# A change to a kernel

A Trainium2 kernel in raw Bass. Each change is traced through the code before it is run; then its result is given, and at the end why.

## The inputs

From the reference program:

~~~python
D_MODEL = 1024
BATCH = 1
SEQ = 256
DEPTH = 1
PLE_DIM = 256
CHUNK = 128
A_GROUPS = 8
A_GROUP_DIM = D_MODEL // A_GROUPS
A_WIDTH = A_GROUPS * A_GROUP_DIM
B_HEADS = 8
B_QK_DIM = 64
B_V_DIM = 2 * B_QK_DIM
B_QK_WIDTH = B_HEADS * 2 * B_QK_DIM
B_WIDTH = B_HEADS * B_V_DIM
Q_BLOCK = 128
ROPE_THETA = 10000.0
LN_EPS = 1e-5
RMS_EPS = 1e-5
DEEPNORM_ALPHA = (2 * DEPTH) ** 0.25
DEEPNORM_BETA = (8 * DEPTH) ** -0.25
IN_SIZES = (A_WIDTH, A_WIDTH, A_WIDTH, B_QK_WIDTH, B_QK_WIDTH, B_WIDTH, B_WIDTH, D_MODEL, D_MODEL)
IN_WIDTH = sum(IN_SIZES)
IN_OFFSETS = tuple(int(o) for o in np.cumsum(IN_SIZES)[:-1])
B_V_OFFSET = 3 * A_WIDTH + 2 * B_QK_WIDTH
MLA_HEADS = 8
MLA_Q_LORA = 256
MLA_KV_LORA = 128
MLA_NOPE = 64
MLA_ROPE = 32
MLA_V = 64
MLA_QK = MLA_NOPE + MLA_ROPE
MLA_WIDTH = MLA_HEADS * MLA_V
FOX_HEADS = 8
FOX_HEAD_DIM = 64
FOX_WIDTH = FOX_HEADS * FOX_HEAD_DIM
IN_COLS = MLA_Q_LORA + MLA_KV_LORA + MLA_ROPE + 3 * FOX_WIDTH + FOX_HEADS + 2 * D_MODEL
def setup_inputs(seed=0):
    out = dict(first_inputs(seed))
    for name, value in second_inputs(seed + 1).items():
        if name != "x":
            out[name + "_2"] = value
    return out
def setup_inputs(seed=0):
    import zlib
    import numpy as np
    out = dict(_drawn_inputs(seed))
    spreads = {}
    factors = {'a_ln_g': 5.131,
     'a_ln_b': 5.83,
     'a_b_s': 2.785,
     'b_lam_k1': 8.0,
     'b_lam_q2': 8.0,
     'b_subln_g': 6.486,
     'g_mix_norm_2': 3.579,
     'g_q_lat_2': 8.0,
     'g_kv_lat_2': 6.692,
     'g_final_2': 7.84,
     'g_ffn_norm_2': 2.908}
    for name, (base, spread) in spreads.items():
        noise = np.random.default_rng([zlib.crc32(name.encode()), seed]).standard_normal(out[name].shape)
        drawn = base * np.exp(spread * noise) if base else spread * noise
        out[name] = __import__('jax').numpy.asarray(drawn.astype(out[name].dtype))
    for name, factor in factors.items():
        out[name] = (out[name] * factor).astype(out[name].dtype)
    return out
~~~

## The kernel

This version passes the check below. Parts that the changes do not touch are left out, as marked.

~~~python
from contextlib import ExitStack
import concourse.bass as bass
from concourse import mybir
F32 = mybir.dt.float32
I32 = mybir.dt.int32
F32R = mybir.dt.float32r
ALU = mybir.AluOpType
ACT = mybir.ActivationFunctionType
AX = mybir.AxisListType
NS = 5
NH = 6
NE = 9
NP = 32
UNITS = [(0,)] + [(2 * q + 1, 2 * q + 2) for q in range(13)] + [(27,), (28,), (29,), (30,), (31,)]
# ... lines 15 to 24 left out
    def wait_ge(self, sem, v):
        if self.met.get(sem.name, 0) < v:
            self.met[sem.name] = v
            self.e.wait_ge(sem, v)
class Events:
    def __init__(self, sem, names=()):
        self.sem, self.n, self.at = sem, 0, {}
# ... lines 32 to 35 left out
        self.at[name] = self.n
# ... lines 37 to 53 left out
def two_blocks(nc, D, out):
    ctx = ExitStack()
    with ctx:
# ... lines 57 to 61 left out
        def place(name, shape, dt=F32, at=None):
            n = 4
            for q in shape[1:]:
                n *= q
            off = pos[0] if at is None else at
            if at is None:
                pos[0] += -(-n // 32) * 32
            return nc.alloc_sbuf_tensor_at(name, shape, dt, offset=base + off)
# ... lines 70 to 87 left out
        gbuf_at = pos[0]
# ... lines 89 to 99 left out
        X1 = pos[0]
# ... lines 101 to 113 left out
        att = place("att", [128, 2, 768])
# ... lines 115 to 121 left out
        K = 1024
        ring2 = place("ring2", [128, 3, 2048], at=X0)
        assert X0 + 13 * 8192 <= X1
        MR, HL, XL = X0 + 40 * K, X0 + 48 * K, X0 + 88 * K
        ht3 = place("ht3", [128, 8, 256], at=gbuf_at)
        h3hl = place("h3hl", [128, 2, 2, 1024], F32R, at=HL)
        xe = place("xe", [128, 8, 512], at=XL)
        yy = place("yy", [128, 2, 1024], F32R, at=HL + 16 * K)
# ... lines 130 to 136 stand in the diff
        gtt = place("gtt", [128, 2, 2, 64], at=X1 + 57 * K)
        pp = [place("pp0", [128, 8 * CAP], F32R, at=stri_at), place("pp1", [128, 8 * CAP], F32R, at=brd_at)]
        slots_all = place("slots_all", [128, (X1 + 90 * K - gbuf_at) // 4], at=gbuf_at)
        shT = place("shT", [128, 2, 256], at=rt_at)
# ... lines 141 to 146 stand in the diff
        hb = place("hb", [128, 256], at=HL + 12 * K)
        xp = place("xp", [128, 2, 1024], at=HL + 16 * K)
        shb = place("shb", [128, 8, 320], at=XL)
        fb = place("fb", [128, 2, 1024], at=XL)
        bt = place("bt", [128, 2, 512], at=HL + 12 * K)
        junk = place("junk", [128, 2, 1024], at=HL + 4 * K)
# ... lines 153 to 159 left out
        def half(c):
            return slice(512 * c, 512 * c + 512)
        def tok(m):
            return slice(128 * m, 128 * m + 128)
# ... lines 164 to 182 left out
        GATES, SLOTS, SLOT = gbuf, cols[:, 67:69], cols[:, 69:70]
# ... lines 184 to 275 left out
        place_at = [X1 + 32 * K, X1 + 58 * K, X1 + 16 * K, ring_pair(nloads - 5), X0 + 32 * K, ring_pair(nloads - 2),
                    X0 + 72 * K, X1, X1 + 74 * K]
        assert len(place_at) == NE and (nloads - 3) % NS == NS - 1 and (nloads - 2) % NS == 0
# ... lines 279 to 285 stand in the diff
        for i in range(NP):
            load2(("g", i), D["w_exp_gate_2"][i])
            load2(("u", i), D["w_exp_up_2"][i])
# ... lines 289 to 293 left out
        def at_place(a, n):
            a = (a - gbuf_at) // 4
# ... lines 296 to 307 left out
        xt_in = [sem(f"xt_in{q}") for q in range(4)]
# ... lines 309 to 322 left out
        sel_set, gt_set, rk_set, cnt_set, silu_a, sh_v, pick, gate_set, sh_pe, comb, th_g, two_set = (sem(n) for n in (
            "sel_set", "gt_set", "rk_set", "cnt_set", "silu_a", "sh_v", "pick", "gate_set", "sh_pe", "comb", "th_g", "two_set"))
# ... lines 325 to 328 left out
        unit_of = {i: u for u, pairs in enumerate(UNITS) for i in pairs}
        first_of_unit = {pairs[0]: u for u, pairs in enumerate(UNITS)}
# ... lines 331 to 336 stand in the diff
            return 2 * u + 2
        def row_gate(u, m):
            return gslot[:, 2 * (u % 4) + m:2 * (u % 4) + m + 1]
        def quarters(i):
            return [(slice(32 * t, 32 * t + 32), (t + swapped(i)) % 2) for t in range(4)]
        def gated_y(i, c):
            return 2 * (i - NG) + c + 1
        def y_of(i):
            return yz if i == NP - 2 else yy
# ... lines 346 to 357 left out
        pe_aux, aux_a, aux_v, aux_p = (Events(sem(n)) for n in ("pe_aux", "aux_a", "aux_v", "aux_p"))
        aux_names, bank_no, last_in, was_in = [], {}, {}, {}
        def aux(name, by, at=None):
            pe_aux.add(name)
            {"v": aux_v, "a": aux_a, "p": aux_p}[by].add(name)
            bank_no[name] = at if at is not None else 4 + len(aux_names) % 4
            was_in[name] = last_in.get(bank_no[name])
            last_in[bank_no[name]] = name
            aux_names.append(name)
        def read(name):
            ev = next(q for q in (aux_v, aux_a, aux_p) if name in q.at)
            return ev.sem, ev.at[name]
# ... lines 370 to 402 left out
        PAIRS_IN = {"fv": ((), ((0, 0),)), "g0": (((0, 1),), ((0, 2),)), "g1": (((0, 3),), ((0, 4),)),
# ... lines 404 to 474 left out
        for j in range(1, NP + 1):
# ... lines 476 to 485 left out
            if j == NP - 1:
                aux(("h", j), "a", 3)
# ... lines 488 to 494 stand in the diff
                aux(("p", first_of_unit[j + 1]), "p", 0)
        def bank(name):
            return PS[bank_no[name]]
# ... lines 498 to 500 left out
        th = Events(sem("th"))
        for name, groups in (("yaT", (0, 4)), ("ybT", (0, 4)), ("mT", (0, 4)), ("hT", (0, 4)), ("ofT", (0,)),
                             ("omT", (0,)), ("mT2", (0, 4)), ("h3", (0, 4))):
# ... lines 504 to 510 stand in the diff
        def pair_of(name, m, j0, q):
            L, k0 = PAIR_TO[name]
            return L[:, q, k0 + j0:k0 + j0 + 4, tok(m)]
# ... lines 514 to 577 left out
        def ov_scalar(e):
            e.wait_ge(comb, COMB)
            e.wait_ge(aux_v.sem, aux_v.n)
# ... lines 581 to 588 left out
        def ov_vector(e):
            e.wait_ge(comb, COMB)
            e.wait_ge(aux_a.sem, aux_a.n)
            for m in range(2):
                for c in range(2):
                    e.tensor_copy(fb[:, m, half(c)], PS[4 + 2 * m + c][:, :]).then_inc(ov_bank, 1)
# ... lines 595 to 616 left out
        def _(e):
# ... lines 618 to 636 left out
            def emptied(i):
# ... lines 638 to 640 left out
                elif i == 0:
                    w.wait_ge(pe_aux.sem, pe_aux.at[("o2", 7)])
# ... lines 643 to 666 left out
            for i, (kind, parts) in enumerate(loads):
# ... lines 668 to 671 left out
                if i < 2:
                    src = parts[0][2]
                    for q, s in enumerate((halves_in[i], slot_sem[i])):
                        k = 2 * i + q
                        e.dma_start(XTF[:, 2 * k:2 * k + 2, :], D["xT"][:, 2 * k:2 * k + 2]).then_inc(xt_in[k], 16)
# ... lines 677 to 689 left out
            for m in range(2):
                for j0 in (0, 4):
                    w.wait_ge(*read(("h3T", m, j0)))
# ... lines 693 to 705 left out
            w.wait_ge(comb, COMB)
            w.wait_ge(aux_v.sem, aux_v.n)
            w.wait_ge(aux_a.sem, aux_a.n)
            over(e, many, ov_sync)
            for m in range(2):
                w.wait_ge(res_v, m + 1)
                e.dma_start(out[tok(m), half(1)], fb[:, m, half(1)]).then_inc(outs[0], 16)
        @block.gpsimd
# ... lines 714 to 721 stand in the diff
                v, s, n = mring[:, q % 2, half(k % 2)], cond[:, k:k + 1], 15 * (q // 4) + 2 * k
                w.wait_ge(mod_in[q % 2], 16 * (q // 2 + 1))
                if k == 0:
# ... lines 725 to 765 left out
            w.wait_ge(*read(("mod", 11)))
# ... lines 767 to 791 left out
        def _(e):
# ... lines 793 to 798 left out
            def take(name):
                if was_in_bank(name):
                    w.wait_ge(*read(was_in_bank(name)))
# ... lines 802 to 804 left out
            def wait_read(*names):
                for name in names:
                    w.wait_ge(*read(name))
# ... lines 808 to 854 left out
            def project(lead, L, ready, at={}):
                for name in names_of[lead]:
                    for c in MOD_SUM.get(name, ()):
                        mod_sum(c)
                four = len(blocks[lead]) == 4
                for s, (_, halves) in enumerate(steps_of[lead]):
                    for g, m in halves:
                        w.wait_ge(hi, g + 1)
                        hi_g, lo_g = hi_of(g), pieces[g][3]
                        name, n = block_of[g]
                        o = PS[bank_of[name] + m][:, 0:pieces[g][2]]
                        if n == 0 and two_before[name]:
                            w.wait_ge(*evacuated(two_before[name], m))
                        for k in range(2):
                            kk = 2 * n + k
                            ready(m, kk)
                            mm(o, L[:, 0, kk, tok(m)], hi_g[:, k, :], kk == 0, False)
                            mm(o, L[:, 1, kk, tok(m)], hi_g[:, k, :], False, False)
                        w.wait_ge(lo, g + 1)
                        for k in range(2):
                            kk = 2 * n + k
                            x = mm(o, L[:, 0, kk, tok(m)], lo_g[:, k, :], False, kk == 2 * len(blocks[name]) - 1)
                        x.then_inc(pe_w, 1)
                    if s == 1 and four:
                        between(lead, 0)
                    if s in at:
                        at[s]()
                between(lead, 1 if four else 0)
# ... lines 883 to 1132 left out
            def onto(n, l, r, stop, opened=False, start=False):
                return e.matmul(PS[n][:, :], l, r, start=start, stop=stop, skip_group_check=not opened)
            def combine(i, m):
# ... lines 1136 to 1143 left out
                for c in range(2):
                    for q in range(2):
                        x = onto(4 + 2 * m + c, ppt[:, u % 4, tok(m)], y_of(i)[:, q, half(c)], i >= NG - 1 and q == 1,
                                 i < NG, i == 0 and q == 0)
                x.then_inc(comb, 1)
            def combine_unit(u):
                for i in UNITS[u]:
# ... lines 1151 to 1157 stand in the diff
                for c in range(2):
                    wait_read(("p", u), ("d", i, c))
                    for m in range(2):
                        for q in range(2):
                            x = onto(4 + 2 * m + c, ppt[:, u % 4, tok(m)], yy[:, q, half(c)], q == 1)
                        x.then_inc(comb, 1)
            def shared_down():
# ... lines 1165 to 1170 left out
                x.then_inc(sh_pe, 1)
# ... lines 1172 to 1191 left out
            def combine_both(i):
                if grouped(i):
                    if i in last_of_unit:
                        combine_unit(last_of_unit[i])
                    return
                for m in range(2):
                    combine(i, m)
# ... lines 1199 to 1210 left out
            for j in range(1, NP - 1):
                if j > 1:
                    turn_h(j - 1)
                    gate_up(j)
                else:
# ... lines 1216 to 1225 stand in the diff
                        gather(j // 4 + 1)
                    turn_next_p(j)
                    down(j - 1)
            turn_h(NP - 2)
            gate_up(NP - 1)
            combine_both(NP - 3)
# ... lines 1232 to 1234 left out
            combine_both(NP - 2)
            combine_last(NP - 1)
            w.wait_ge(aux_v.sem, aux_v.n)
# ... lines 1238 to 1241 left out
        def _(e):
            w = Waits(e)
            side = Side()
            def act(o, i, f, **kw):
                return e.activation(o, i, f, **kw)
            def done(name, m):
                w.wait_ge(pe_w, pe_at[(blocks[name][-1], m)])
            def aux_done(name):
                w.wait_ge(pe_aux.sem, pe_aux.at[name])
# ... lines 1251 to 1281 left out
            def head_norm():
                w.wait_ge(*read(("o", 7)))
# ... lines 1284 to 1304 left out
            def weights_of_head(s):
                if 1 <= s < 9:
# ... lines 1307 to 1310 left out
                    act(att[:, h % 2, 0:384], bank(("t", h))[:, 0:384], ACT.Copy).then_inc(aux_a.sem, 1)
# ... lines 1312 to 1321 left out
                    act(att[:, (n - 1) % 2, 384:768], bank(("t2", n - 1, 1))[:, 0:384], ACT.Copy).then_inc(aux_a.sem, 1)
# ... lines 1323 to 1330 left out
            def project(name, dst=None, f=ACT.Copy, pre=None, at={}):
                four = len(blocks[name]) == 4
                for n, (t, _) in enumerate(steps_of[name]):
                    for g in ready_with[t]:
                        i, view, *_ = pieces[g]
                        if g < 4:
                            w.wait_ge(xt_in[g], 16)
                            act(L0[:, 0, 2 * g:2 * g + 2, :], XTF[:, 2 * g:2 * g + 2, :], ACT.Copy).then_inc(x_hi, 1)
                        w.wait_ge(*((halves_in[i], 16) if g in (0, 2) else (slot_sem[i % NS], slot_at[i])))
                        if g >= NH:
                            w.wait_ge(pe_w, both(g - NH))
                        act(hi_of(g), view, ACT.Copy).then_inc(hi, 1)
                        if g > 3:
                            side.step(STEPS)
                    if n == 1 and four:
                        for h in HEADS_IN.get(name, ()):
                            weights_of_head(h)
                        for n0, q in pairs_in(name, 0):
                            weights_of_pair(n0, q)
                    if n == 2 and four:
                        for h in HEADS_IN.get(name, ()):
                            probs_of_head(h)
                        for n0, q in pairs_in(name, 0):
                            probs_of_pair(n0, q)
                    if n in at:
                        at[n]()
                if dst:
                    keep(name, dst, f, pre)
                for n0, q in pairs_in(name, 1 if four else 0):
                    weights_of_pair(n0, q)
                    probs_of_pair(n0, q)
            def turned(name, dst, width=128, pre=None, groups=(0, 4)):
                for j0 in groups:
# ... lines 1364 to 1366 left out
                    act(dst[0:width, j0:j0 + 4, tok(1)],
                        bank((name, 1, j0))[0:width, :].rearrange("p (j t) -> p j t", j=4), ACT.Copy).then_inc(aux_a.sem, 1)
            def rounded(name, groups=(0, 4), tokens=(0, 1)):
                for j0 in groups:
                    for m in tokens:
                        aux_done((name, m, j0))
                        act(pair_of(name, m, j0, 0), bank((name, m, j0))[:, :].rearrange("p (j t) -> p j t", j=4),
                            ACT.Copy).then_inc(th.sem, 1)
# ... lines 1375 to 1408 left out
            act(pL[:, 0], p_raw[:, :, :], ACT.Copy).then_inc(p_hi, 1)
# ... lines 1410 to 1415 left out
            project("bb0", at={9: lambda: rounded("mT", tokens=(0,))})
            def ln_square(m):
# ... lines 1418 to 1423 stand in the diff
                w.wait_ge(x2_set, 2 * m + c + 1)
                act(GA[:, m, half(c)], R[:, m, half(c)], ACT.Square,
# ... lines 1426 to 1429 left out
            def h_round(m, j0):
                tmp = rt[:, j0 // 4, :].rearrange("p (j t) -> p j t", j=4)
                if (m, j0) != (0, 0):
# ... lines 1433 to 1436 left out
                    for j in range(4):
                        x = act(tmp[:, j, :], bank(("hT", m, j0))[:, 128 * j:128 * j + 128], ACT.Identity,
                                scale=Am[:, j0 + j:j0 + j + 1], bias=modcol[:, 0, j0 + j:j0 + j + 1])
                    x.then_inc(aux_a.sem, 1)
                w.wait_ge(*read(("hT", m, j0)))
                act(pair_of("hT", m, j0, 0), tmp, ACT.Copy).then_inc(th.sem, 1)
            def first_rows():
                rounded("mT", tokens=(1,))
                act(st[:, 255:256], ones[:, 0:1], ACT.Sqrt)
            def first_squares():
                square(0, 0)
                square(0, 1)
# ... lines 1449 to 1455 stand in the diff
            square(1, 1)
            square_root(1)
# ... lines 1458 to 1463 left out
            def fox(name, buf):
                project(name)
                done(name, 1)
                act(heads(buf, 1, 66)[:, :, 0:64], PS[bank_of[name] + 1][:, :].rearrange("p (h d) -> p h d", d=64),
                    ACT.Copy).then_inc(ev_a.sem, 1)
# ... lines 1469 to 1471 left out
            act(FT, FT, ACT.Exp, scale=-1.0).then_inc(own_a, 1)
# ... lines 1473 to 1476 left out
            def middle():
                for c in range(2):
                    aux_done(("qu", c, 1))
                    act(QU[:, 1, 384 * c:384 * c + 384], bank(("qu", c, 1))[:, 0:384], ACT.Copy).then_inc(aux_a.sem, 1)
                for c in range(2):
# ... lines 1482 to 1484 left out
                    act(heads(V2, 1, 64)[:, 4 * c:4 * c + 4, :], s[:, :, 64:128], ACT.Copy).then_inc(aux_a.sem, 1)
# ... lines 1486 to 1506 left out
            def h3_shift(m):
                w.wait_ge(gate_out, 16)
                aux_done(("h3T", m, 4))
                for j in range(4, 8):
                    x = act(ht3[:, j, tok(m)], bank(("h3T", m, 4))[:, 128 * (j - 4):128 * (j - 4) + 128], ACT.Identity,
                            scale=Af[:, j:j + 1], bias=modcol[:, 2, j:j + 1])
# ... lines 1513 to 1519 left out
            def h3_high(m):
                for j0 in (0, 4):
                    aux_done(("h3", m, j0))
                    act(h3hl[:, 0, m, 128 * j0:128 * j0 + 512], bank(("h3", m, j0))[:, :], ACT.Copy).then_inc(th.sem, 1)
# ... lines 1524 to 1540 left out
            def turned_ranks():
                aux_done("rT")
                act(rgt[:, 0, :], bank("rT")[:, 0:256], ACT.Copy).then_inc(aux_a.sem, 1)
            def turned_gates():
                aux_done("gT")
                act(rgt[:, 1, :], bank("gT")[:, 0:256], ACT.Copy).then_inc(th_g, 1)
            def turned_shared():
                aux_done("sT")
                act(shT[:, :, :], bank("sT")[:, :].rearrange("p (m n) -> p m n", m=2), ACT.Copy).then_inc(aux_a.sem, 1)
            def gathered(g, ks=range(0, 8, 2)):
                if g:
                    aux_done(("gu", 4 * g - 1))
                for k in ks:
                    aux_done(("g", g, k))
                    act(xe[:, k, :], bank(("g", g, k))[:, :], ACT.Copy).then_inc(aux_a.sem, 1)
# ... lines 1556 to 1563 left out
            def turned_h(i, dst):
# ... lines 1565 to 1567 left out
                act(dst, bank(("h", i))[:, 0:256], ACT.Copy).then_inc(aux_a.sem, 1)
            def high(i, c):
                u = unit_of[i]
                if i < NG:
                    aux_done(("d", i, c))
                    w.wait_ge(*read(("p", u)))
                    if i:
                        w.wait_ge(comb, combined(u - 1))
                    act(y_of(i)[:, 0, half(c)], bank(("d", i, c))[:, :], ACT.Copy, scale=row_gate(u, 0)).then_inc(th.sem, 1)
                else:
                    w.wait_ge(gated_v, gated_y(i, c))
                    act(y_of(i)[:, 0, half(c)], plain_y(i)[:, 1, half(c)], ACT.Copy).then_inc(th.sem, 1)
            def rows_left(i):
                u = unit_of[i]
                aux_done(("d", i, 0))
                w.wait_ge(*read(("p", u)))
                w.wait_ge(comb, combined(u - 1))
# ... lines 1585 to 1590 stand in the diff
                silu(j)
                if j == 1:
                    turned_shared()
                if j == NP - 1:
# ... lines 1595 to 1601 stand in the diff
                    high(j - 1, 1)
                if j == 4:
                    w.wait_ge(cnt_set, 1)
# ... lines 1605 to 1609 left out
            def square3(c, m):
                w.wait_ge(comb, 2 * NU - 2 + 2 * c + m + 1)
# ... lines 1612 to 1624 left out
            for m in range(2):
                w.wait_ge(root_v, 3 + m)
                w.wait_ge(fin_v, m + 1)
                act(fb[:, m, half(0)], fb[:, m, half(0)], ACT.Copy, scale=st[:, 70 + m:71 + m]).then_inc(res_a, 1)
                w.wait_ge(res_a, m + 1)
                e.dma_start(out[tok(m), half(0)], fb[:, m, half(0)]).then_inc(outs[1], 16)
# ... lines 1631 to 1633 left out
        def _(e):
# ... lines 1635 to 1639 left out
            def tsc(o, a, s1, s2, op0, op1):
                return e.tensor_scalar(o, a, s1, s2, op0, op1) if op1 is not None else e.tensor_scalar(o, a, s1, None, op0)
            def stt(o, a, s, b, op0, op1):
                return e.scalar_tensor_tensor(out=o, in0=a, scalar=s, in1=b, op0=op0, op1=op1)
# ... lines 1644 to 1650 left out
            def aux_done(name):
                w.wait_ge(pe_aux.sem, pe_aux.at[name])
# ... lines 1653 to 1770 left out
            def mod_sum(c):
# ... lines 1772 to 1784 left out
                x.then_inc(aux_v.sem, 1)
# ... lines 1786 to 1798 left out
            def maxes_of_head(s):
                if s >= 2:
# ... lines 1801 to 1803 left out
                    tt(OO[:, :, 128 * h:128 * h + 128], bank(("o", h))[:, 0:256].rearrange("p (m d) -> p m d", m=2),
                       spread(rc0, 128), ALU.mult).then_inc(aux_v.sem, 1)
                if s < 8:
                    maxes([("s", s, u) for u in range(2)], stats_at(s), 1.0)
            def probs_of_head(s):
                if s < 8:
                    st0 = stats_at(s)
                    w.wait_ge(*read(("s", s, 1)))
# ... lines 1812 to 1816 left out
                    mine(stt(nr, st[:, st0:st0 + 4].rearrange("p (q u) -> p q u", u=2)[:, :, 0], nlam,
                             rc.rearrange("p (q u) -> p q u", u=2)[:, :, 1], ALU.mult, ALU.mult))
                    wait_mine()
                    for qt in range(2):
                        sl = slice(128 * qt, 128 * qt + 128 * (qt + 1))
                        x = stt(E[:, 0, sl], E[:, 1, sl], nr[:, qt:qt + 1], E[:, 0, sl], ALU.mult, ALU.add)
# ... lines 1823 to 1833 stand in the diff
                    w.wait_ge(*read(("s2", n - 2, 1)))
                    mine(e.reciprocal(st[:, st0 + 8:st0 + 12], st[:, st0:st0 + 4]))
                    rc = st[:, st0 + 8:st0 + 12].rearrange("p (q u) -> p q u", u=2)
                    aux_done(("o2", n - 2))
                    wait_mine()
                    for m in range(2):
                        x = tt(mla_o[:, m, 128 * p:128 * p + 128].rearrange("p (u d) -> p u d", u=2),
                               bank(("o2", n - 2))[:, 0:256].rearrange("p (m u d) -> p m u d", m=2, u=2)[:, m],
                               spread(rc[:, m, :], 64), ALU.mult)
# ... lines 1843 to 1857 stand in the diff
                            w.wait_ge(x_hi, g + 1)
                            tt(L0[:, 1, s, :], XTF[:, s, :], L0[:, 0, s, :].bitcast(F32), ALU.subtract).then_inc(x_lo, 1)
                        w.wait_ge(hi, g + 1)
                        tt(pieces[g][3], pieces[g][1], hi_of(g).bitcast(F32), ALU.subtract).then_inc(lo, 1)
                        if g > 3 and not aside and not passes:
                            side.step(STEPS)
                    if n == 0 and passes:
                        side.step(1)
                    if n == 1 and four:
                        for h in HEADS_IN.get(name, ()):
                            maxes_of_head(h)
                        between(name, 0)
                    if n in (1, 2) and aside:
                        side.step(aside)
                    if n == 3 and four:
                        for h in HEADS_IN.get(name, ()):
                            probs_of_head(h)
                        if passes:
                            side.step(1)
                    if n in at:
                        at[n]()
                if evac:
                    for m in range(2):
                        evac(m, PS[bank_of[name] + m][:, :])
                between(name, 1 if four else 0)
            def layer_norm(lg, lb):
# ... lines 1884 to 1896 left out
                for m in range(2):
                    stt(VA[:, m, :], VA[:, m, :], st[:, 70 + m:71 + m], lb, ALU.mult, ALU.add).then_inc(va_n, 1)
                    yield
            def head_norm():
# ... lines 1901 to 1911 left out
                tsc(ssq, ssq, 1.0 / 128, 1e-5, ALU.mult, ALU.add).then_inc(hn_v, 1)
# ... lines 1913 to 1929 left out
            def completed(name, groups=(0, 4), tokens=(0, 1)):
                for j0 in groups:
                    for m in tokens:
                        w.wait_ge(th.sem, th.at[(name, m, j0)])
                        tt(pair_of(name, m, j0, 1), bank((name, m, j0))[:, :].rearrange("p (j t) -> p j t", j=4),
                           pair_of(name, m, j0, 0).bitcast(F32), ALU.subtract).then_inc(aux_v.sem, 1)
            def turned(name, dst, width=128, pre=None):
                for j0 in (0, 4):
# ... lines 1938 to 1940 left out
                    e.tensor_copy(dst[0:width, j0:j0 + 4, tok(0)],
                                  bank((name, 0, j0))[0:width, :].rearrange("p (j t) -> p j t", j=4)).then_inc(aux_v.sem, 1)
# ... lines 1943 to 2005 left out
            def branch(name, c, buf, gate, total, sem_):
                def evac(m, b):
# ... lines 2008 to 2011 left out
                    if total is not None:
                        w.wait_ge(*evacuated(name, m))
                        tt(total[:, m, half(c)], total[:, m, half(c)], o, ALU.add).then_inc(sem_, 1)
# ... lines 2015 to 2037 left out
            def less_mean(m):
# ... lines 2039 to 2041 left out
                tsc(st[:, 74 + m:75 + m], st[:, 72 + m:73 + m], -1.0 / 1024, None, ALU.mult, None).then_inc(ln_v, 1)
# ... lines 2043 to 2046 left out
            def variance(m):
                w.wait_ge(ln_a, 2 * m + 1)
                tsc(st[:, 76 + m:77 + m], st[:, 168 + m:169 + m], 1.0 / 1024, 1e-5, ALU.mult, ALU.add).then_inc(ln_v, 1)
            def scale(m):
# ... lines 2051 to 2053 left out
            def scaled(m, c):
                stt(R[:, m, half(c)], XN[:, m, half(c)], st[:, 78 + m:79 + m], lb[:, half(c)], ALU.mult, ALU.add)                    .then_inc(x2_set, 1)
            def root(m, v_sem, a_sem, post):
# ... lines 2057 to 2059 left out
                tsc(v, v, 1.0 / 1024, 1e-6, ALU.mult, ALU.add).then_inc(v_sem, 1)
                w.wait_ge(a_sem, m + 1)
                post(e.reciprocal(st[:, 70 + m:71 + m], v))
            def mean_square(m, v_sem):
# ... lines 2064 to 2066 left out
                tsc(v, v, 1.0 / 1024, 1e-6, ALU.mult, ALU.add).then_inc(v_sem, 1)
            def diagonal(m):
# ... lines 2069 to 2071 left out
                tsc(DIAG(m), ident[:, :], st[:, 70 + m:71 + m], None, ALU.mult, None).then_inc(xn_set, 1)
            def h_rows(q):
                return rt[:, q, :].rearrange("p (j t) -> p j t", j=4)
            def h_shift(j0):
# ... lines 2076 to 2080 left out
                x.then_inc(aux_v.sem, 1)
            def h_low(m, j0):
                w.wait_ge(th.sem, th.at[("hT", m, j0)])
                tt(pair_of("hT", m, j0, 1), h_rows(j0 // 4), pair_of("hT", m, j0, 0).bitcast(F32), ALU.subtract)                    .then_inc(h_lo, 1)
            def first_rows():
# ... lines 2086 to 2088 left out
                variance(0)
                wo(0, 1)
                scale(0)
                scaled(0, 0)
                scaled(0, 1)
            def second_rows():
                w.wait_ge(sq_a, 2)
                mean_square(0, rt_v)
                wo(1, 1)
                less_mean(1)
# ... lines 2099 to 2106 stand in the diff
                scaled(1, 1)
                h_low(0, 4)
            def third_rows():
# ... lines 2110 to 2115 left out
            project("wo0", at={3: early_rows, 7: first_rows, 8: second_rows,
# ... lines 2117 to 2136 left out
            for base_ in (64, 136):
# ... lines 2138 to 2143 left out
                tsc(v, v, 1e-6, None, ALU.add, None).then_inc(lat_v, 1)
# ... lines 2145 to 2159 left out
            def rope_lat():
                w.wait_ge(*read(("qu", 1, 1)))
                w.wait_ge(*read(("qu", 1, 0)))
# ... lines 2163 to 2180 left out
            tt(FZ, FZ, FT, ALU.subtract).then_inc(lf_set, 1)
            project("fk", fox_evac("fk", FK))
            for m in range(2):
# ... lines 2184 to 2187 left out
                x.then_inc(aux_v.sem, 1)
            aux_done("F")
            tsc(FL, bank("F")[:, 0:16], 8.0, None, ALU.mult, None).then_inc(aux_v.sem, 1)
            for buf, name, acc, one, sg in ((FQ, "fq", 64, 65, 1.0), (FK, "fk", 65, 64, -1.0)):
                for m in range(2):
# ... lines 2193 to 2195 left out
                    w.wait_ge(*read("F"))
# ... lines 2197 to 2202 left out
            def middle():
                for c in range(2):
                    aux_done(("qu", c, 0))
                    e.tensor_copy(QU[:, 0, 384 * c:384 * c + 384], bank(("qu", c, 0))[:, 0:384]).then_inc(aux_v.sem, 1)
                for c in range(2):
# ... lines 2208 to 2210 left out
                    e.tensor_copy(heads(V2, 0, 64)[:, 4 * c:4 * c + 4, :], s[:, :, 64:128]).then_inc(aux_v.sem, 1)
                turned("qf", QM, 66)
                turned("kf", KMT, 66)
# ... lines 2214 to 2220 stand in the diff
            project("g2")
            completed("ofT", (0,))
            project("g3")
            w.wait_ge(*read(("mod", 9)))
            mine(stt(Af, modcol[:, 3, :], 1.0, cols[:, 56:64], ALU.add, ALU.mult))
# ... lines 2226 to 2234 left out
            def wp(c, m):
                o, s = R[:, m, half(c)], B(2)[:, m, half(c)]
                done(f"wp{c}", m)
                tt(s, PS[bank_of[f"wp{c}"] + m][:, :], GATES[:, 0, half(c)], ALU.mult).then_inc(ev_v.sem, 1)
                w.wait_ge(*evacuated(f"wp{c}", m))
                tt(o, o, s, ALU.add).then_inc(r2_set, 1)
            def scaled_rows(m):
# ... lines 2242 to 2245 left out
                tsc(xp[:, m, :], R[:, m, :], st[:, 70 + m:71 + m], None, ALU.mult, None).then_inc(xp_set, 1)
            def h3_low(m):
                for j0 in (0, 4):
                    w.wait_ge(th.sem, th.at[("h3", m, j0)])
                    c = slice(128 * j0, 128 * j0 + 512)
                    tt(h3hl[:, 1, m, c], bank(("h3", m, j0))[:, :], h3hl[:, 0, m, c].bitcast(F32), ALU.subtract)\
                        .then_inc(aux_v.sem, 1)
            def h3_shift(m, q):
# ... lines 2254 to 2258 left out
                x.then_inc(aux_v.sem if q else first_v, 1)
# ... lines 2260 to 2330 left out
            def shared_act(m):
                w.wait_ge(silu_a, m + 1)
                tt(sh_[:, m, 0:256], sh_[:, m, 0:256], bank(("sh", m))[:, 64:320], ALU.mult).then_inc(aux_v.sem, 1)
            aux_done("rank")
            b = bank("rank")
            stt(RK, b[:, 0:128].rearrange("p (m e) -> p m e", m=2), 1.0, SEL, ALU.add, ALU.mult).then_inc(rk_set, 1)
            w.wait_ge(rk_set, 1)
            for m in range(2):
                tt(pp[m].rearrange("p (e c) -> p e c", e=8), iota[:, :].unsqueeze(1).to_broadcast([128, 8, CAP]),
                   spread(RK[:, m, 0:8], CAP), ALU.is_equal).then_inc(pick, 1)
# ... lines 2341 to 2347 left out
            tsc(GT, GT, 2.5, None, ALU.mult, None).then_inc(gt_set, 1)
# ... lines 2349 to 2352 left out
            e.tensor_reduce(st[:, 52:53], b[:, 128:256], AX.X, ALU.max).then_inc(aux_v.sem, 1)
            w.wait_ge(*read("rank"))
            e.tensor_copy(cnt[:, :], st[:, 52:53]).then_inc(cnt_set, 1)
            shared_act(1)
            def selectors(g):
                if g:
                    aux_done(("g", g - 1, 7))
                for m in range(2):
                    tt(pp[m].rearrange("p (e c) -> p e c", e=8), iota[:, :].unsqueeze(1).to_broadcast([128, 8, CAP]),
                       spread(RK[:, m, 8 * g:8 * g + 8], CAP), ALU.is_equal).then_inc(pick, 1)
            def gathered(g, ks=range(1, 8, 2)):
                if g:
                    aux_done(("gu", 4 * g - 1))
                for k in ks:
                    aux_done(("g", g, k))
                    e.tensor_copy(xe[:, k, :], bank(("g", g, k))[:, :]).then_inc(aux_v.sem, 1)
            def turned_p(u):
                aux_done(("p", u))
                b = bank(("p", u))
                if u >= 4:
# ... lines 2373 to 2379 stand in the diff
                        g = b[:, 256 * m + 128:256 * m + 256]
                        x = e.scalar_tensor_tensor(out=g, in0=g, scalar=1.0, in1=ppt_plain[:, u % 4, tok(m)], op0=ALU.mult,
                                                   op1=ALU.mult, accum_out=row_gate(u, m))
                    x.then_inc(aux_p.sem, 1)
                    return
                flip = swapped(UNITS[u][0])
                for m in range(2):
                    x = tsc(ppt[:, u % 4, tok(m)], b[:, tok(m)], SLOTS[:, (m + flip) % 2:(m + flip) % 2 + 1], None,
                            ALU.is_equal, None)
# ... lines 2389 to 2393 left out
            def gated(i):
# ... lines 2395 to 2397 left out
                tt(hh[:, 1, :], bank(("gu", i))[:, 256:512], hh[:, 0, :], ALU.mult).then_inc(aux_v.sem, 1)
            gathered(0, (1, 3))
            w.wait_ge(th_g, 1)
            tt(rgt[64:128, 1, :], bank("gT")[64:128, 0:256], rgt[64:128, 1, :].bitcast(F32), ALU.subtract)\
                .then_inc(aux_v.sem, 1)
# ... lines 2403 to 2406 left out
            def times_gate(i):
                w.wait_ge(gate_in, 16)
                u = unit_of[i]
                w.wait_ge(comb, combined(u - 1 if i < NP - 2 else unit_of[NG] - 1 if i == NP - 2 else u - 2))
                w.wait_ge(*read(("p", u)))
                for c in range(2):
                    aux_done(("d", i, c))
                    stt(plain_y(i)[:, 1, half(c)], bank(("d", i, c))[:, :], row_gate(u, 0), gate[:, half(c)], ALU.mult,
                        ALU.mult).then_inc(gated_v, 1)
            def low(i, c):
                w.wait_ge(th.sem, th.at[("d", i, c)])
                o, h = y_of(i)[:, 1, half(c)], y_of(i)[:, 0, half(c)].bitcast(F32)
                if i < NG:
                    x = stt(o, bank(("d", i, c))[:, :], row_gate(unit_of[i], 0), h, ALU.mult, ALU.subtract)
# ... lines 2421 to 2426 stand in the diff
                w.wait_ge(*read(("p", u)))
                w.wait_ge(comb, combined(u - 1))
                for s, m in quarters(i):
                    x = tsc(yy_plain[s, m, half(1)], bank(("d", i, 1))[s, :], row_gate(u, m)[s, :], None, ALU.mult, None)
                x.then_inc(aux_v.sem, 1)
            def banks_with_gate_and_rows():
                w.wait_ge(gate_in, 16)
                w.wait_ge(comb, combined(unit_of[NG] - 1))
                for m in range(2):
# ... lines 2436 to 2438 left out
                    for c in range(2):
                        x = tt(PS[4 + 2 * m + c][:, :], bt[:, c, :], R[:, m, half(c)], ALU.add)
# ... lines 2441 to 2443 left out
            for j in range(1, NP):
                gated(j)
                if j % 4 == 3 and j + 1 < NP:
                    gathered(j // 4 + 1)
                if j + 1 in first_of_unit:
# ... lines 2449 to 2455 stand in the diff
                    low(j - 1, 1)
                if j - 1 == NG:
# ... lines 2458 to 2468 left out
            for m in range(2):
                w.wait_ge(fin_a, m + 1)
                tt(fb[:, m, half(0)], PS[4 + 2 * m][:, :], gfin[:, half(0)], ALU.mult).then_inc(fin_v, 1)
# ... lines 2472 to 2474 left out
            for m in range(2):
# ... lines 2476 to 2478 left out
                w.wait_ge(comb, 2 * NU + m + 1)
# ... lines 2480 to 2554 left out
~~~

## The check

Each version is built for the chip and then run in the instruction-level simulator with its race detector on. The run must end, and the outputs must be finite and agree with the reference within bounds. A version can fail by a data race, a semaphore race, a deadlock, NaN or inf, wrong values, a read of memory that it has not written, or a refusal by the build. The simulator fills memory that was never written with NaN and refuses most reads of bytes that still belong to an earlier tile.

## Change 1, to the kernel above

~~~diff
--- before.py
+++ after.py
@@ -130,7 +130,7 @@
         sh_ = place("sh_", [128, 2, 768], at=HL + 16 * K)
         hh = place("hh", [128, 3, 256], at=X1 + 48 * K)
         ppt = place("ppt", [128, 4, 256], F32R, at=X1 + 51 * K)
-        ppt_plain = place("ppt_plain", [128, 4, 256], at=X1 + 51 * K)
+        ppt_plain = ppt[:, :, :].bitcast(F32)
         two = [place("two0", [128, 2, 128], F32R, at=X1 + 55 * K), place("two1", [128, 2, 128], F32R, at=rt_at + 2560)]
         rgt = place("rgt", [128, 2, 256], F32R, at=X1 + 56 * K)
         rkz = place("rkz", [128, 2, 2, 64], at=X1 + 56 * K)
@@ -141,6 +141,7 @@
         assert base + X1 + 90 * K <= nc.sbuf_usable_end
         gate = place("gate", [128, 1024], at=HL)
         gfin = place("gfin", [128, 1024], at=XL + 8 * K)
+        y_lo = place("y_lo", [128, 2, 1024], F32R, at=gbuf_at)
         yz = place("yz", [128, 2, 1024], F32R, at=HL + 4 * K)
         yz_plain = place("yz_plain", [128, 2, 1024], at=HL + 4 * K)
         yy_plain = place("yy_plain", [128, 2, 1024], at=HL + 16 * K)
@@ -279,7 +280,7 @@
         first_of = {name: pieces[blocks[name][0]][0] for name in ("g3", "wp0", "wp1")}
         early = {first_of["g3"]: "shared", first_of["wp0"] + 1: 0, first_of["wp1"]: 1}
         loads2, at2 = [], {}
-        NS_AT = 20
+        NS_AT = 10
         def load2(name, src):
             at2[name] = len(loads2)
             loads2.append(src)
@@ -331,6 +332,8 @@
         last_of_unit = {pairs[-1]: u for u, pairs in enumerate(UNITS)}
         def grouped(i):
             return len(UNITS[unit_of[i]]) == 2
+        def in_parts(i):
+            return grouped(i) and i > NS_AT
         def swapped(i):
             return i % 4 // 2
         def combined(u):
@@ -488,7 +491,7 @@
             if downs_last(j) and j + 1 in first_of_unit:
                 aux(("p", first_of_unit[j + 1]), "p", 0)
             if j < NP:
-                aux(("d", j - 1, 0), "a" if grouped(j - 1) else "v", 1), aux(("d", j - 1, 1), "v", 2)
+                aux(("d", j - 1, 0), "a" if grouped(j - 1) and not in_parts(j - 1) else "v", 1), aux(("d", j - 1, 1), "v", 2)
             else:
                 aux(("d", j - 1, 0), "v", 0), aux(("d", j - 1, 1), "v", 3)
             if j + 1 in first_of_unit and not downs_last(j):
@@ -504,7 +507,7 @@
             for j0, m in turn_order(name, groups):
                 th.add((name, m, j0))
         for i in range(NP):
-            if not grouped(i):
+            if not grouped(i) or in_parts(i):
                 th.add(("d", i, 0)), th.add(("d", i, 1))
         PAIR_TO = {"yaT": (L1, 0), "ybT": (L0, 0), "mT": (L1, 0), "hT": (L0, 0), "omT": (L1, 0), "ofT": (L1, 4),
                    "mT2": (L0, 0)}
@@ -714,8 +717,8 @@
         def _(e):
             w = Waits(e)
             for n, (dst, src) in enumerate(consts):
-                if n == 4:
-                    w.wait_ge(xt_in[1], 16)
+                if n == 0:
+                    w.wait_ge(xt_in[2], 16)
                 e.dma_start(dst, src).then_inc(consts_in, 16)
             def mod_part(q, k):
                 c, acc = in_turn[q // 4], macc[:, in_turn[q // 4] % 2, :]
@@ -1151,7 +1154,11 @@
                     wait_read(("p", u), ("d", i, 0), ("d", i, 1))
                 for m in range(2):
                     for c in range(2):
-                        x = onto(4 + 2 * m + c, ppt_plain[:, u % 4, tok(m)], yy_plain[:, m, half(c)], False, True)
+                        if in_parts(UNITS[u][0]):
+                            for y in (yy, y_lo):
+                                x = onto(4 + 2 * m + c, ppt[:, u % 4, tok(m)], y[:, m, half(c)], False, True)
+                        else:
+                            x = onto(4 + 2 * m + c, ppt_plain[:, u % 4, tok(m)], yy_plain[:, m, half(c)], False, True)
                     x.then_inc(comb, 1)
             def combine_last(i):
                 u = unit_of[i]
@@ -1216,10 +1223,13 @@
                     turn_shared()
                 if j == NS_AT:
                     shared_down()
+                sooner = j >= 2 and in_parts(j - 2)
+                if sooner:
+                    combine_both(j - 2)
                 if not downs_last(j):
                     down(j - 1)
                     turn_next_p(j)
-                if j >= 2:
+                if j >= 2 and not sooner:
                     combine_both(j - 2)
                 if downs_last(j):
                     if j % 4 == 3:
@@ -1418,6 +1428,7 @@
                 w.wait_ge(ln_v, 2 * m + 1)
                 act(UA[:, m, :], R[:, m, :], ACT.Square, bias=st[:, 74 + m:75 + m],
                     accum_out=st[:, 168 + m:169 + m]).then_inc(ln_a, 1)
+            def ln_root(m):
                 w.wait_ge(ln_v, 2 * m + 2)
                 act(st[:, 76 + m:77 + m], st[:, 76 + m:77 + m], ACT.Sqrt).then_inc(ln_a, 1)
             def square(m, c):
@@ -1449,7 +1460,10 @@
             def roots():
                 square_root(0)
                 ln_square(1)
-            project("wo0", at={3: first_rows, 7: lambda: ln_square(0), 8: first_squares, 9: roots})
+            def first_variance():
+                ln_square(0)
+                ln_root(0)
+            project("wo0", at={3: first_rows, 7: first_variance, 8: first_squares, 9: roots, 10: lambda: ln_root(1)})
             h_round(0, 0)
             h_round(0, 4)
             square(1, 0)
@@ -1585,6 +1599,15 @@
                 for s, m in quarters(i):
                     x = act(yy_plain[s, m, half(0)], bank(("d", i, 0))[s, :], ACT.Copy, scale=row_gate(u, m)[s, :])
                 x.then_inc(aux_a.sem, 1)
+            def high_rows(i):
+                u = unit_of[i]
+                w.wait_ge(*read(("p", u)))
+                w.wait_ge(comb, combined(u - 1))
+                for c in range(2):
+                    aux_done(("d", i, c))
+                    for s, m in quarters(i):
+                        x = act(yy[s, m, half(c)], bank(("d", i, c))[s, :], ACT.Copy, scale=row_gate(u, m)[s, :])
+                    x.then_inc(th.sem, 1)
             many = None
             for j in range(1, NP):
                 turned_h(j - 1, hh[:, 2, :])
@@ -1595,7 +1618,9 @@
                     turned_h(j, hb[:, :])
                 if j % 4 == 3 and j + 1 < NP:
                     gathered(j // 4 + 1)
-                if grouped(j - 1):
+                if in_parts(j - 1):
+                    high_rows(j - 1)
+                elif grouped(j - 1):
                     rows_left(j - 1)
                 else:
                     high(j - 1, 0)
@@ -1823,11 +1848,6 @@
                     x.then_inc(prob, 1)
             def pair(n0, s, scale):
                 n = n0 + s
-                if 1 <= s < 5:
-                    aux_done(("t2", n - 1, 0))
-                    if n - 1 >= 2:
-                        aux_done(("o2", n - 3))
-                    e.tensor_copy(att[:, (n - 1) % 2, 0:384], bank(("t2", n - 1, 0))[:, 0:384]).then_inc(aux_v.sem, 1)
                 if s >= 2:
                     p = s - 2
                     st0 = stats_at(n - 2)
@@ -1843,15 +1863,28 @@
                     x.then_inc(aux_v.sem, 1)
                 if s < 4:
                     maxes([("s2", n, u) for u in range(2)], stats_at(n), scale)
+            def turned_weights(n0, s):
+                n = n0 + s
+                if 1 <= s < 5:
+                    aux_done(("t2", n - 1, 0))
+                    if n - 1 >= 2:
+                        aux_done(("o2", n - 3))
+                    e.tensor_copy(att[:, (n - 1) % 2, 0:384], bank(("t2", n - 1, 0))[:, 0:384]).then_inc(aux_v.sem, 1)
             def between(name, n):
                 for n0, s in PAIRS_IN[name][n] if name in PAIRS_IN else ():
+                    if not ahead(name, n):
+                        turned_weights(n0, s)
                     pair(n0, s, 1.0 / (96.0 ** 0.5) if n0 else 0.125)
+            def ahead(name, n):
+                return n == 1 and len(PAIRS_IN[name][1]) == 1
             def project(name, evac=None, at={}, aside=0, passes=False):
                 for q in names_of[name]:
                     for c in MOD_SUM.get(q, ()):
                         mod_sum(c)
                 four = len(blocks[name]) == 4
                 for n, (t, _) in enumerate(steps_of[name]):
+                    if n == 3 and four and name in PAIRS_IN and ahead(name, 1):
+                        turned_weights(*PAIRS_IN[name][1][0])
                     for g in ready_with[t]:
                         if g < 4:
                             s = slice(2 * g, 2 * g + 2)
@@ -2099,8 +2132,8 @@
                 diagonal(0)
                 times_gain(1)
                 mod_sum(9)
+                variance(1)
                 h_shift(0)
-                variance(1)
                 scale(1)
                 h_low(0, 0)
                 scaled(1, 0)
@@ -2214,7 +2247,7 @@
             project("fv", fv_evac, at={1: middle})
             job = side.add(rope_lat())
             for name in ("g0", "g1"):
-                project(name, aside=9)
+                project(name, aside=6)
             side.finish(job)
             turned("qm", QM, 96, ("s2", 3, 1))
             turned("km", KMT, 96, ("s2", 3, 1))
@@ -2373,7 +2406,7 @@
                     w.wait_ge(comb, combined(u - 4))
                 if len(UNITS[u]) == 2:
                     for m in range(2):
-                        x = tsc(ppt_plain[:, u % 4, tok(m)], b[:, 256 * m:256 * m + 128], SLOT, None, ALU.is_equal, None)
+                        x = tsc(ppt[:, u % 4, tok(m)], b[:, 256 * m:256 * m + 128], SLOT, None, ALU.is_equal, None)
                     mine(x)
                     wait_mine()
                     for m in range(2):
@@ -2421,6 +2454,17 @@
                 else:
                     x = tt(o, plain_y(i)[:, 1, half(c)], h, ALU.subtract)
                 x.then_inc(aux_v.sem, 1)
+            def low_rows(i):
+                u = unit_of[i]
+                w.wait_ge(*read(("p", u)))
+                w.wait_ge(comb, combined(u - 1))
+                w.wait_ge(sh_pe, 1)
+                for c in range(2):
+                    w.wait_ge(th.sem, th.at[("d", i, c)])
+                    for s, m in quarters(i):
+                        x = stt(y_lo[s, m, half(c)], bank(("d", i, c))[s, :], row_gate(u, m)[s, :],
+                                yy[s, m, half(c)].bitcast(F32), ALU.mult, ALU.subtract)
+                    x.then_inc(aux_v.sem, 1)
             def rows_right(i):
                 u = unit_of[i]
                 aux_done(("d", i, 1))
@@ -2449,7 +2493,9 @@
                     turned_p(first_of_unit[j + 1])
                 if j - 1 >= NG:
                     times_gate(j - 1)
-                if grouped(j - 1):
+                if in_parts(j - 1):
+                    low_rows(j - 1)
+                elif grouped(j - 1):
                     rows_right(j - 1)
                 else:
                     low(j - 1, 0)
~~~

### Trace

1. Hunks in order.
- H1: `ppt_plain` becomes a bitcast view of `ppt` instead of a second tensor at X1+51K.
- H2: new `y_lo` [128,2,1024] F32R at `gbuf_at`, 8 KiB per partition.
- H3: `NS_AT` 20 to 10; `shared_down()` moves earlier.
- H4: `in_parts(i)` = grouped and i > NS_AT.
- H5, H6: for in_parts pairs, ("d",i,0) is released on `aux_v`, and `th` gets both ("d",i,c) events.
- H7: GpSimd waits on `xt_in[2]` before the first constant.
- H8: `combine_unit` multiplies `ppt` with `yy` and `y_lo`; banks 4 to 7, `comb`.
- H9: `sooner` puts `combine_both(j-2)` before `down(j-1)`.
- H10, H11: `ln_root` split from `ln_square`; `ln_root(1)` at step 10 of "wo0".
- H12, H13: ScalarE `high_rows` writes `yy`, increments `th`.
- H14, H15: the `att` copy becomes `turned_weights`, issued ahead at step 3; `aux_v` order.
- H16: `variance(1)` before `h_shift(0)`.
- H17: `aside` 9 to 6.
- H18: `turned_p` writes `ppt` (F32R) for grouped units.
- H19, H20: VectorE `low_rows` writes `y_lo`, increments `aux_v`.

2. Unit indices. Grouped pairs are 1..26, unit u holds (2u-1, 2u). in_parts holds for 11..26, which are units 6..13 whole; unit 5 is (9,10) and stays plain. So `in_parts(UNITS[u][0])` agrees for both pairs of each unit, and no unit is split.

3. H1, H18: names. Before, grouped units wrote and read `ppt_plain`, single units `ppt`. Now every write and read of these bytes goes under `ppt`. The selector holds 0 and 1 from `is_equal`, exact in F32R. The bitcast slices have dim 0 as partitions, as with `hi_of(g).bitcast(F32)`. Plain units 1..5 feed an F32 view with F32 `yy_plain`, matching dtypes. One name remains, so no stale-owner read arises here.

4. H2: `y_lo` covers gbuf_at..gbuf_at+8192, exactly `ht3` ([128,8,256] × 4 B = 8192). Who last reads `ht3`? Its readers are in lines left out; `x.then_inc(sh_pe, 1)` ends `shared_down`. `low_rows` has `w.wait_ge(sh_pe, 1)`. `shared_down` is issued at j = 10; the first `low_rows(11)` runs at VectorE j = 12. The PSUM page of the Trainium skill states that matmuls start and complete in program order, so `sh_pe` ≥ 1 covers all TensorE reads issued before it. `slots_all` also starts at `gbuf_at`, but the printed `place_at` entries are at X0 or X1 offsets or ring pairs. `ov_*` runs after `comb` ≥ COMB. On the printed lines the write is ordered after earlier TensorE readers.

5. H3: does `shared_down` at j = 10 have its inputs? `shT` comes from `turned_shared` at j = 1. Its weight load is in left-out lines; whether `NS_AT`, defined beside `load2`, places that load is not printed. No printed line contradicts the move.

6. Coverage of `yy` and `y_lo`. `quarters(i)` gives m = (t + swapped(i)) % 2 with swapped = i % 4 // 2. Unit 6: swapped(11)=1, swapped(12)=0. Unit 7: 13→0, 14→1. Unit 13: 25→0, 26→1. The two pairs of a unit write complementary (quadrant, m) cells, both halves c, so all of [128,2,1024] is written under `yy` and `y_lo` before `combine_unit` reads. `low_rows` reads `yy[s, m, half(c)]`, the very cells `high_rows(i)` wrote, after `th.at[("d", i, c)]`. All operands of the stt start at the same partition s, and only one tensor input is in PSUM.

7. Event counts. `th`: `high_rows` increments twice per pair; the table adds two per in_parts i, in order of i: ("d",0,·), 11..26, 27..31, which is ScalarE's loop order. `aux_v`: `low_rows` increments twice, ("d",i,0) then ("d",i,1), both now registered "v". `aux_a` loses ("d",i,0) and `rows_left(i)` is no longer called for it. Counts agree. `comb` still gets one increment per m.

8. Hazards on the new rows. Overwrite of `yy`/`y_lo` against the previous combine: both writers wait `comb ≥ combined(u - 1)`. Unit 6 writing `yy` over `yy_plain` bytes is ordered by combined(5). `combine_unit` waits `wait_read(("p", u), ("d", i, 0), ("d", i, 1))`, now both `aux_v` from `low_rows`, which follows `th`, so both parts are ready. Banks 1 and 2: ScalarE reads bank 1 (c=0), then increments; VectorE reads bank 1 after that while ScalarE reads bank 2; VectorE reads bank 2 after the second `th`. No two engines share a bank at once. Reuse by `down` waits through `take` on the VectorE release, the later reader. `high(27, c)` after unit 13 is in the branch `i < NG` or behind `times_gate`, each waiting on `comb`. The accumulation flags stay start=False, stop=False. Each hazard has its wait.

9. H9: deadlock question. At j = 14, `combine_both(12)` runs unit 6 before `down(13)`. It needs `low_rows(11)`, `low_rows(12)`; the latter sits in VectorE j = 13 after `gated(13)` and, since 14 is not first of a unit, no `turned_p`. It needs `down(12)` (TensorE j = 13) and combined(5) (j = 12, not sooner as 10 is plain). At j = 28, unit 13 needs `low_rows(26)` at VectorE j = 27, preceded by `gathered(7)` and `turned_p` of pair 28, fed by TensorE j = 27. `high_rows(12)` at ScalarE j = 13 needs no work later than j = 13. Every dependency comes from an earlier trip, so no cycle forms. The combine carries no `pe_aux` increment in the printed lines, so that order is untouched.

10. H14, H15: `aux_v` order. For "fv", PAIRS_IN[1] = ((0,0),), s = 0, so `turned_weights` is empty. For "g0", (0,2) copies ("t2",1,0) at step 3 instead of after `evac`. Between the old and new places lie `lo` increments, `evac`, and `side.step`. `project("g0", aside=…)`, "g1", "g2", "g3" pass no evac; with aside the side steps run only at n = 1, 2. The order ("t2"), then ("o2") stays. TensorE produces ("t2",1,0); where is left out. A cycle would need it to come after `lo` of the pieces that VectorE issues at step 3. If `four` were false, `between` uses n = 0 and `ahead` is false, so the copy is never lost. The waits moved with the block.

11. H10, H11, H16. `ln_a` order stays square0, root0, square1, root1 (steps 7, 7, 9, 10). VectorE has a `third_rows` hook and the at-table continues in left-out lines; whether step 10 exists is not printed. `scale(1)` in VectorE step 8 needs `ln_root(1)`, which follows ScalarE's step 10 `hi` work, possibly waiting `pe_w` ≥ both(g − NH), six pieces back; those pieces' `lo` were issued before the hook at step 8. `variance(1)` needs `ln_square(1)` after `less_mean(1)`, issued earlier; `ln_v` order is unchanged. No printed cycle.

12. H7: `xt_in[2]` is incremented by the sync loop at i = 1, q = 0 (k = 2), with no printed dependence on `consts_in`. H17: `side.finish(job)` completes what the smaller `aside` leaves, before `turned("qm")`.

13. Weighing. No printed line yields a certain fault. The riskiest new access is the VectorE write to `y_lo` over `ht3`, closed by `w.wait_ge(sh_pe, 1)`. Residual risks, in order: a deadlock from `ln_root(1)` at step 10 or the ahead copy, a race or wrong weights from the earlier `shared_down`, a build refusal over the bitcast view. The forecast is a pass.

Verdict before the run: it passes the check (chance of passing: 62 in 100).

### Result

The version passed the check. It also gave the right result on a Trainium2 chip.

## Why change 1 passed

A near version read memory that it had not written, or went out of bounds:

~~~text
RuntimeError: Attempt to read data for sbuf tensor ppt_plain_98 (id: 56) accessed memory that's potentially conflicting with
  - ppt_97 (line 69, 
~~~

From that version to this one (the hunks that bear on the fault; 9 others are left out):

~~~diff
--- before.py
+++ after.py
@@ -131,5 +131,5 @@
         hh = place("hh", [128, 3, 256], at=X1 + 48 * K)
         ppt = place("ppt", [128, 4, 256], F32R, at=X1 + 51 * K)
-        ppt_plain = place("ppt_plain", [128, 4, 256], at=X1 + 51 * K)
+        ppt_plain = ppt[:, :, :].bitcast(F32)
         two = [place("two0", [128, 2, 128], F32R, at=X1 + 55 * K), place("two1", [128, 2, 128], F32R, at=rt_at + 2560)]
         rgt = place("rgt", [128, 2, 256], F32R, at=X1 + 56 * K)
@@ -2391,7 +2406,6 @@
                     w.wait_ge(comb, combined(u - 4))
                 if len(UNITS[u]) == 2:
-                    p = ppt if in_parts(UNITS[u][0]) else ppt_plain
                     for m in range(2):
-                        x = tsc(p[:, u % 4, tok(m)], b[:, 256 * m:256 * m + 128], SLOT, None, ALU.is_equal, None)
+                        x = tsc(ppt[:, u % 4, tok(m)], b[:, 256 * m:256 * m + 128], SLOT, None, ALU.is_equal, None)
                     mine(x)
                     wait_mine()
~~~

The weakest place was the name under which the selector bytes are written and read. In `turned_p`, grouped units write `ppt[:, u % 4, tok(m)]`, and the `scalar_tensor_tensor` right after reads `in1=ppt_plain[:, u % 4, tok(m)]`. The line `ppt_plain = ppt[:, :, :].bitcast(F32)` makes both names one tensor, so that read meets bytes written under its own name.

The near version kept `place("ppt_plain", [128, 4, 256], at=X1 + 51 * K)` as a second tensor and wrote through `p = ppt if in_parts(UNITS[u][0]) else ppt_plain`. For units 6 to 13 the selector went in as `ppt` and was read as `ppt_plain`. The message names that pair: a read of `ppt_plain_98` conflicting with `ppt_97`. It names no instruction; the read is likely that stt at unit 6, the first unit in parts.

The rule is the check's, and the message shows it at work: most reads are refused where the bytes belong to another tensor. The kernel before change 1 also had both tensors, protected because grouped units wrote and read `ppt_plain` alike. Both names cover the same bytes, and `mine(x)` with `wait_mine()` stands between write and read, so the fault is likely checker only; no run of the near version on the chip is shown.

The trace in hindsight. The forecast was right. Step 3 decided it: "One name remains, so no stale-owner read arises here", which is the fault the near version met. 

Step 13 ranked the `y_lo` write over `ht3` as riskiest and gave the view only a build risk; the near run points at the aliased `ppt` read.

Steps 4, 5, 10 and 11 rested on left-out lines: the readers of `ht3`, the load for `shared_down`, the producer of ("t2",1,0), the existence of step 10 of "wo0". Step 8 took `NG` unprinted.

The pass settles the doubts of deadlock from `ln_root(1)` and `turned_weights`, of a race from `NS_AT = 10`, and of a build refusal, for the schedules run.

To carry over. When two tensors are placed at one SBUF offset and a change moves a write from one name to the other, list every later read of those bytes and check that it uses the name that wrote them last; a bitcast view of the one tensor keeps a single owner.
